# A change to a kernel

A Trainium2 kernel in raw Bass. Each change is traced through the code before it is run; then its result is given, and at the end why.

## The inputs

From the reference program:

~~~python
D_MODEL = 1024
BATCH = 1
SEQ = 512
DEPTH = 1
MIX_WIDTH = D_MODEL
SGU_WIDTH = MIX_WIDTH // 2
SGU_HEADS = 4
SGU_HEAD_DIM = SGU_WIDTH // SGU_HEADS
SGU_CHUNK = 128
RET_WIDTH = MIX_WIDTH - SGU_WIDTH
RET_HEADS = 4
RET_HEAD_DIM = RET_WIDTH // RET_HEADS
RET_CHUNK = 128
ROPE_BASE = 10000.0
IN_WIDTH = 2 * SGU_WIDTH + 4 * RET_WIDTH
IN_SPLITS = (SGU_WIDTH, 2 * SGU_WIDTH, 2 * SGU_WIDTH + RET_WIDTH,
             2 * SGU_WIDTH + 2 * RET_WIDTH, 2 * SGU_WIDTH + 3 * RET_WIDTH)
PEER_HEADS = 8
PEER_N_KEYS = 128
PEER_N_EXPERTS = PEER_N_KEYS * PEER_N_KEYS
PEER_TOPK = 16
PEER_QUERY_DIM = 256
PEER_KEY_DIM = PEER_QUERY_DIM // 2
PEER_TOKEN_BLOCK = 128
LN_EPS = 1e-5
GN_EPS = 1e-5
DEEPNORM_ALPHA = (2.0 * DEPTH) ** 0.25
DEEPNORM_BETA = (8.0 * DEPTH) ** -0.25
kernel_name = "hybrid_sgu_retention_peer_deepnorm"
_drawn_inputs = setup_inputs
def setup_inputs(seed: int = 0) -> dict:
    key = jax.random.key(seed)
    ks = jax.random.split(key, 20)
    f32 = jnp.float32
    nrm = lambda k, shape, scale: jax.random.normal(k, shape, f32) * scale
    base_decay = jnp.asarray(np.log(2.0 ** (5.0 + np.arange(RET_HEADS)) - 1.0), f32)
    return {
        "x": jax.random.normal(ks[0], (BATCH, SEQ, D_MODEL), f32),
        "w_in": nrm(ks[1], (DEPTH, D_MODEL, IN_WIDTH), D_MODEL ** -0.5),
        "sgu_ln_w": 1.0 + nrm(ks[2], (DEPTH, SGU_WIDTH), 0.02),
        "sgu_ln_b": nrm(ks[3], (DEPTH, SGU_WIDTH), 0.02),
        "sgu_w_s": nrm(ks[4], (DEPTH, SGU_HEADS, SGU_CHUNK, SGU_CHUNK), SGU_CHUNK ** -0.5),
        "sgu_b": 1.0 + nrm(ks[5], (DEPTH, SGU_HEADS, SGU_CHUNK), 0.02),
        "ret_decay_fwd": base_decay[None] + nrm(ks[6], (DEPTH, RET_HEADS), 0.05),
        "ret_decay_bwd": base_decay[None] + nrm(ks[7], (DEPTH, RET_HEADS), 0.05),
        "ret_gn_w": 1.0 + nrm(ks[8], (DEPTH, RET_WIDTH), 0.02),
        "w_out": nrm(ks[9], (DEPTH, MIX_WIDTH, D_MODEL), DEEPNORM_BETA * MIX_WIDTH ** -0.5),
        "ln1_w": 1.0 + nrm(ks[10], (DEPTH, D_MODEL), 0.02),
        "ln1_b": nrm(ks[11], (DEPTH, D_MODEL), 0.02),
        "peer_w_q": nrm(ks[12], (DEPTH, D_MODEL, PEER_HEADS * PEER_QUERY_DIM), D_MODEL ** -0.5),
        "peer_sub_keys": nrm(ks[13], (DEPTH, PEER_HEADS, 2, PEER_N_KEYS, PEER_KEY_DIM), PEER_KEY_DIM ** -0.5),
        "peer_u": nrm(ks[14], (DEPTH, PEER_N_EXPERTS, D_MODEL), D_MODEL ** -0.5),
        "peer_v": nrm(ks[15], (DEPTH, PEER_N_EXPERTS, D_MODEL), DEEPNORM_BETA),
        "ln2_w": 1.0 + nrm(ks[16], (DEPTH, D_MODEL), 0.02),
        "ln2_b": nrm(ks[17], (DEPTH, D_MODEL), 0.02),
    }
def setup_inputs(seed=0):
    import zlib
    import numpy as np
    out = dict(_drawn_inputs(seed))
    spreads = {}
    factors = {'sgu_ln_w': 3.209,
     'sgu_ln_b': 3.275,
     'sgu_b': 3.139,
     'ret_gn_w': 3.358,
     'ln2_w': 2.855,
     'ln2_b': 2.874}
    for name, (base, spread) in spreads.items():
        noise = np.random.default_rng([zlib.crc32(name.encode()), seed]).standard_normal(out[name].shape)
        drawn = base * np.exp(spread * noise) if base else spread * noise
        out[name] = __import__('jax').numpy.asarray(drawn.astype(out[name].dtype))
    for name, factor in factors.items():
        out[name] = (out[name] * factor).astype(out[name].dtype)
    return out
~~~

## The kernel

This version passes the check below. Parts that the changes do not touch are left out, as marked.

~~~python
import numpy as np
import concourse.bass as bass
from concourse import mybir
from contextlib import ExitStack
P = 128
SEQ, D = 512, 1024
NT = SEQ // P
KC = D // P
GW = 512
HEADS = 4
PH, TOPK, NK = 8, 16, 128
RING = 8
TILE0 = 4
GATHERED = 2
GUNITS = GATHERED * PH
DENSE = (NT - GATHERED) * P
HALF = NK // 2
DRING = 4
FILL = list(range(16, HALF)) + list(range(16))
HEAD_ORDER = list(range(TILE0, PH)) + list(range(TILE0))
ALPHA = 2.0 ** 0.25
EPS = 1e-5
SCALE = float(P) ** -0.5
STRIP = 2 * SEQ - P
NEG = -3.0e38
GV, GU, GQ, GK, GRV, GG = range(6)
GROUP_COL = {GV: 512, GU: 0, GQ: 1024, GK: 1536, GRV: 2048, GG: 2560}
WRING = 4
WPART = 4
def static_jobs():
    jobs = []
    def add(kind, *arg, by):
        jobs.append((kind, arg, by))
    def split(g, *parts):
        for c in parts:
            jobs.append(("split", (g, c), None))
    def transposed(t):
        add("xT", t, 0, by="dve")
        add("xT", t, 1, by="dve")
# ... lines 40 to 71 left out
    def score(h):
        for m in range(NT):
            add("score", h, m, by="dve")
# ... lines 75 to 110 left out
    after = {(0, 4): (0,), (0, 14): (1,), (0, 26): (2,), (1, 6): (8,), (1, 14): (9,), (1, 22): (10,), (1, 30): (11,)}
    for r in range(2):
        for n in range(HALF // 2):
            add("act", r, n, by="act")
            for u in after.get((r, n), ()):
                jobs.append(("gelu", (u,), None))
        if r == 0:
            jobs.append(("gates", (), None))
            add("selT", 0, by="act")
            add("selT", 1, by="act")
        for n in range(DENSE // 8):
            add("gate", r, n, by="dve")
        for u in range(3, 8) if r == 0 else range(12, GUNITS):
# ... lines 124 to 128 left out
    for i, (kind, arg, by) in enumerate(jobs):
        if kind in ("split", "norm", "scale", "gelu", "gates", "expert"):
# ... lines 131 to 153 left out
def layer(nc, x, w_in, sgu_ln_w, sgu_ln_b, sgu_w_s, sgu_b, decay_fwd, decay_bwd, gn_w, w_out, ln1_w, ln1_b,
          w_q, sub_keys, peer_u, peer_v, ln2_w, ln2_b, rope, u_blocks, out):
    f32, i32 = mybir.dt.float32, mybir.dt.int32
    u32 = mybir.dt.uint32
    f32r = mybir.dt.float32r
    ALU, ACT = mybir.AluOpType, mybir.ActivationFunctionType
    AX = mybir.AxisListType
    JOBS, USED, FRONT = static_jobs()
    BANK = {(kind,) + arg: (b, n) for kind, arg, _, b, n in JOBS}
    ctx = ExitStack()
    with ctx:
        def sb(name, shape, dt=f32):
            return ctx.enter_context(nc.sbuf_tensor(name, shape, dt))
        def sem(name):
            return ctx.enter_context(nc.semaphore(name))
        def parts(name, shape):
            with nc.sbuf_tensor(name, shape, f32r) as view:
                return view
# ... lines 172 to 175 left out
        urow = [rows[:, s, :] for s in range(RING)]
        vrow = [rows[:, RING + s, :] for s in range(RING)]
        xlo = parts("x_lo", [P, NT * D])[:, :].rearrange("p (t k n) -> p t k n", t=NT, k=KC)
        xh = sb("xh", [P, NT * D])
        xhi = parts("x_hi", [P, KC * SEQ])[:, :].rearrange("p (k n) -> p k n", k=KC)
        xT = sb("xT", [P, KC, SEQ])
        def w_lo(g):
            return wparts[:, 2 * (g % 2), :, :]
        def w_hi(g):
            return wparts[:, 2 * (g % 2) + 1, :, :]
        def w_full(g):
            return wring[:, 2 * (g % 2), :, :]
# ... lines 188 to 192 left out
        S = pool_mem[:, 0:8192]
# ... lines 194 to 197 left out
        X = pool_mem[:, 4096:20480].rearrange("p (i n) -> p i n", i=HALF)
        lnp2 = S[:, 0:2048].rearrange("p (a n) -> p a n", a=2)
        S4 = S.rearrange("p (t q n) -> p t q n", t=NT, q=2 * PH)
        rv = S[:, 0:2048].rearrange("p (t n) -> p t n", t=NT)
        gate = S[:, 2048:4096].rearrange("p (t n) -> p t n", t=NT)
# ... lines 203 to 211 left out
        acc_rows = [y[:, t * D:(t + 1) * D] for t in range(GATHERED)]
# ... lines 213 to 222 left out
        ohj = y[:, 3072:4096].rearrange("p (b t n) -> p b t n", b=2, t=4)
        ohi = sb("ohi", [P, 2, 4, HALF])
        work = sb("work", [P, 768])
        ident = sb("ident", [P, P])
        iota = sb("iota", [P, NK])
# ... lines 228 to 231 left out
        top = sb("top", [P, 2, TOPK])
        topi = sb("topi", [P, 2, TOPK], u32)
        topf = sb("topf", [P, 2, TOPK])
        pos = sb("pos", [P, TOPK], u32)
        posab = sb("posab", [P, 2, TOPK], u32)
        posf = sb("posf", [P, 2, TOPK])
        pick = sb("pick", [P, 2, TOPK])
        best = sb("best", [P, GUNITS, TOPK])
        idx = sb("idx", [P, GUNITS, TOPK], i32)
        negmax = sb("negmax", [P, GUNITS])
        esum = sb("esum", [P, GUNITS])
        rsum = sb("rsum", [P, GUNITS])
        dots = sb("dots", [P, GUNITS, TOPK])
        wgt = sb("wgt", [P, GUNITS, TOPK])
        sel = sb("sel", [P, 2, 2, PH, TOPK])
        bestd = sb("bestd", [P, 2 * PH, TOPK])
        gated = sb("gated", [P, 2 * PH, TOPK])
        dsum = sb("dsum", [P, 2 * PH])
        selT = sb("selT", [P, 3, DENSE])
        ps = ctx.enter_context(nc.psum_tensor("ps", [P, 8, 512], f32))
        acc = [ps[:, 2 * k:2 * k + 2, :].rearrange("p a n -> p (a n)") for k in range(2)]
        full = [sem(f"bank_full{b}") for b in range(8)]
        free = [sem(f"bank_free{b}") for b in range(8)]
# ... lines 255 to 280 left out
        s_idx = sem("indices_ready")
        s_u = [sem(f"urow_gathered{s}") for s in range(RING)]
        s_v = [sem(f"vrow_gathered{s}") for s in range(RING)]
        s_dot, s_gel, s_vadd = sem("dots_done"), sem("gelu_ready"), sem("vrows_added")
# ... lines 285 to 287 left out
        s_gates, s_selT = sem("gates_ready"), sem("selT_ready")
        s_oh, s_ohd = sem("onehot_ready"), sem("onehot_used")
        s_act, s_wgtd = sem("dense_gelu_ready"), sem("dense_weights_ready")
# ... lines 291 to 297 left out
        def w_low(engine, g, c):
            ks = slice(c * KC // WPART, (c + 1) * KC // WPART)
            return engine.tensor_tensor(w_lo(g)[:, ks, :], w_full(g)[:, ks, :], w_hi(g)[:, ks, :].bitcast(f32),
                                        ALU.subtract)
# ... lines 302 to 304 left out
            def load_group(g, parts=range(WPART)):
                if g >= 2:
                    sp.wait_ge(s_wdone, g - 1)
                c0, n = GROUP_COL[g], KC // WPART
                for c in parts:
                    sp.dma_start(w_full(g)[:, c * n:(c + 1) * n, :], w_in3[:, c * n:(c + 1) * n, c0:c0 + GW]
                                 ).then_inc(s_w[g % 2][c], 16)
            def load_x(t):
                sp.dma_start(xh[:, t * D:(t + 1) * D], x[0, t * P:(t + 1) * P, :]).then_inc(s_x[t], 16)
# ... lines 314 to 372 left out
        def _(pool):
            nc.gpsimd.memset(ident[:], 0.0).then_inc(s_const, 1)
            nc.gpsimd.iota(iota[:], pattern=[[1, NK]], base=0, channel_multiplier=0,
                           allow_small_or_imprecise_dtypes=True).then_inc(s_const, 1)
            pool.wait_ge(s_const, 2)
            nc.gpsimd.affine_select(out=ident[:], in_=ident[:], compare_op=ALU.not_equal, fill=1.0, base=0,
                                    pattern=[[-1, P]], channel_multiplier=1).then_inc(s_const, 1)
            for g in range(GU, GG + 1):
                for c in range(WPART):
                    pool.wait_ge(s_whi, WPART * g + c + 1)
                    w_low(nc.gpsimd, g, c).then_inc(s_wlo, 1)
                if g == GK:
                    pool.wait_ge(s_mix, HEADS)
                    nc.gpsimd.iota(ahead, pattern=[[1, STRIP]], base=-(SEQ - P), channel_multiplier=-1,
                                   allow_small_or_imprecise_dtypes=True).then_inc(s_const, 1)
            pool.wait_ge(s_gain, 64)
            for t in range(NT):
                pool.wait_ge(s_gate, t + 1)
                nc.gpsimd.tensor_tensor(gate[:, t, :], gate[:, t, :], gains[:, 2, :], ALU.mult).then_inc(s_gg, 1)
            pool.wait_ge(s_gg, NT)
            for h in range(HEADS):
                pool.wait_ge(s_norm, h + 1)
                o = rnorm[:, h, :].rearrange("p (c n) -> p c n", c=NT)
                nc.gpsimd.tensor_tensor(o, o, gate[:, :, h * P:(h + 1) * P], ALU.mult).then_inc(s_rn, 1)
            pool.wait_ge(s_rT, HEADS)
            def gather_u(n):
                u, e = divmod(n, TOPK)
                if e == 0:
                    pool.wait_ge(s_idx, u + 1)
                if n >= RING:
                    pool.wait_ge(s_dot, n - RING + 1)
                nc.gpsimd.indirect_dma_start(urow[n % RING], None, peer_u2,
                                             bass.IndirectOffsetOnAxis(ap=idx[:, u, e:e + 1], axis=0)
                                             ).then_inc(s_u[n % RING], 16)
            def gather_v(n):
                u, e = divmod(n, TOPK)
                if n == 0:
                    pool.wait_ge(s_wdone, 8)
                if n >= RING:
                    pool.wait_ge(s_vadd, n - RING + 1)
                nc.gpsimd.indirect_dma_start(vrow[n % RING], None, peer_v2,
                                             bass.IndirectOffsetOnAxis(ap=idx[:, u, e:e + 1], axis=0)
                                             ).then_inc(s_v[n % RING], 16)
            lag = 2 * TOPK
            for n in range(GUNITS * TOPK + lag):
                if n < GUNITS * TOPK:
                    gather_u(n)
                if n >= lag:
                    gather_v(n - lag)
        @block.scalar
        def _(act):
            A = nc.scalar
            def copy(dst, src):
                return A.activation(dst, src, ACT.Copy)
            def exps(u):
                act.wait_ge(s_best, u + 1)
                A.activation(best[:, u, :], best[:, u, :], ACT.Exp, bias=negmax[:, u:u + 1],
                             accum_out=esum[:, u:u + 1]).then_inc(s_exp, 1)
            act.wait_ge(s_const, 3)
            A.activation(dots[:, 0, 0:1], ident[:, 0:1], ACT.Gelu)
            for kind, arg, by, b, n in JOBS:
# ... lines 434 to 438 left out
                if kind == "gelu":
                    u = arg[0]
                    exps(u)
                    act.wait_ge(s_dot, TOPK * (u + 1))
                    A.activation(dots[:, u, :], dots[:, u, :], ACT.Gelu).then_inc(s_gel, 1)
                    continue
                if kind == "gates":
                    act.wait_ge(s_off, 1)
                    A.activation(gated[:], gated[:], ACT.Exp).then_inc(s_dexp, 1)
                    continue
                if kind == "split":
                    g, c = arg
                    ks = slice(c * KC // WPART, (c + 1) * KC // WPART)
                    act.wait_ge(s_w[g % 2][c], 16 * (g // 2 + 1))
                    copy(w_hi(g)[:, ks, :], w_full(g)[:, ks, :]).then_inc(s_whi, 1)
                    continue
                if by != "act" and kind != "xT":
                    continue
                act.wait_ge(full[b], n + 1)
                bank = ps[:, b, :]
                bank4 = bank.rearrange("p (c n) -> p c n", c=4)
                if kind == "xT":
                    t, half = arg
                    copy(xhi[:, 4 * half:4 * half + 4, t * P:(t + 1) * P], bank4).then_inc(s_xhi, 1)
                elif kind == "gv":
                    A.activation(vln[:, arg[0], :], bank, ACT.Gelu).then_inc(free[b], 1)
                    A.drain().then_inc(s_gv, 1)
                elif kind == "wsT":
                    copy(wsT[:], bank4).then_inc(free[b], 1)
# ... lines 468 to 514 left out
                elif kind == "act":
                    r, n_ = arg
                    i = FILL[2 * n_] if r == 0 else 2 * n_
                    if i == 0 and r == 0:
                        act.wait_ge(s_chosen, 2 * PH)
                    if i == 48 and r == 0:
                        act.wait_ge(s_h, 2 * NT)
                    A.activation(X[:, i:i + 2, :], bank.rearrange("p (i n) -> p i n", i=2), ACT.Gelu
                                 ).then_inc(free[b], 1)
                    if n_ == HALF // 2 - 1:
                        A.drain().then_inc(s_act, 1)
                elif kind == "selT":
                    a = arg[0]
                    copy(selT[:, :, a * P:(a + 1) * P], bank4[:, 0:3, :]).then_inc(free[b], 1)
                    A.drain().then_inc(s_selT, 1)
            for t in range(GATHERED):
                for half in range(2):
                    act.wait_ge(s_ln2, 2 * t + half + 1)
                    c = half * 512
                    act.dma_start(out3[:, t, c:c + 512], acc_rows[t][:, c:c + 512]).then_inc(s_out, 16)
        @block.vector
        def _(dve):
            V = nc.vector
            fence = V.drain
            def rstd(var, n, post=None):
                v, r, a = nw[:, 0, 0:n], nw[:, 3, 0:n], nw[:, 1, 0:n]
                if n == 1:
# ... lines 542 to 563 left out
            def layer_norm(z, w, b, done=None, known=0):
                width = z.shape[-1]
                n = width // 512
                for i in range(known, n):
                    V.bn_stats(st[:, i, :], z[:, i * 512:(i + 1) * 512])
                fence()
                V.bn_aggr(mv[:, 0, :], st[:, 0:n, :].rearrange("p a b -> p (a b)"))
                r = rstd(mv[:, 0, 1:2], 1)
                for i in range(n):
                    c = slice(i * 512, (i + 1) * 512)
                    V.scalar_tensor_tensor(z[:, c], z[:, c], mv[:, 0, 0:1], w[:, c], ALU.subtract, ALU.mult)
                    fence()
                    last = V.scalar_tensor_tensor(z[:, c], z[:, c], r, b[:, c], ALU.mult, ALU.add)
                    if done is not None and i < n - 1:
                        last.then_inc(done, 1)
                return last
# ... lines 580 to 701 left out
            def residual(t, half):
                b, n = BANK["out", t, half]
                if half == 0:
                    dve.wait_ge(s_x[t], 32)
                dve.wait_ge(full[b], n + 1)
                z = xh[:, t * D + half * 512:t * D + half * 512 + 512]
                V.scalar_tensor_tensor(z, z, ALPHA, ps[:, b, :], ALU.mult, ALU.add).then_inc(free[b], 1)
            def first_norm(t, known=0):
                fence()
                layer_norm(xh[:, t * D:(t + 1) * D], lnp[:, 0, :], lnp[:, 1, :], s_h, known).then_inc(s_h, 1)
            def top16(src, values, index, spare):
                V.max(values[:, 0:8], src)
                fence()
                V.max_index(index[:, 0:8], values[:, 0:8], src)
                V.match_replace(spare, values[:, 0:8], src, NEG)
                fence()
                V.max(values[:, 8:16], spare)
                fence()
                V.max_index(index[:, 8:16], values[:, 8:16], spare)
            def choose(scores, values, chosen):
                eq = work[:, 0:512]
                cand = work[:, 0:256]
                spare = work[:, 512:768]
                for p in range(2):
                    top16(scores[:, p, :], top[:, p, :], topi[:, p, :], spare[:, p * NK:(p + 1) * NK])
                fence()
                V.tensor_copy(topf[:], topi[:])
                a = top[:, 0, :].unsqueeze(2).broadcast_to([P, TOPK, TOPK])
                bb = top[:, 1, :].unsqueeze(1).broadcast_to([P, TOPK, TOPK])
                V.tensor_tensor(cand.rearrange("p (a b) -> p a b", a=TOPK), a, bb, ALU.add)
                fence()
                top16(cand, values, pos[:], spare)
                fence()
                V.tensor_scalar(posab[:, 0, :], pos[:], 4, None, ALU.logical_shift_right)
                V.tensor_scalar(posab[:, 1, :], pos[:], 15, None, ALU.bitwise_and)
                fence()
                V.tensor_copy(posf[:], posab[:])
                fence()
                for p in range(2):
                    e3 = eq[:, p * 256:(p + 1) * 256].rearrange("p (k a) -> p k a", a=TOPK)
                    V.tensor_tensor(e3, posf[:, p, :].unsqueeze(2).broadcast_to([P, TOPK, TOPK]),
                                    iota[:, 0:TOPK].unsqueeze(1).broadcast_to([P, TOPK, TOPK]), ALU.is_equal)
                fence()
                for p in range(2):
                    e3 = eq[:, p * 256:(p + 1) * 256].rearrange("p (k a) -> p k a", a=TOPK)
                    V.tensor_tensor(e3, e3, topf[:, p, :].unsqueeze(1).broadcast_to([P, TOPK, TOPK]), ALU.mult)
                fence()
                V.tensor_reduce(chosen, eq.rearrange("p (q k a) -> p q k a", q=2, a=TOPK), AX.X, ALU.add)
                fence()
            def choose_gathered(u):
                t, h = divmod(u, PH)
                if t == 0 and h < TILE0:
                    dve.wait_ge(s_sc0, h + 1)
                elif t == 0:
                    dve.wait_ge(s_sc, 2 * (h - TILE0) + 2)
                else:
                    dve.wait_ge(s_sc, 2 * PH)
                choose(S4[:, t, 2 * h:2 * h + 2, :], best[:, u, :], pick[:])
                V.scalar_tensor_tensor(idx[:, u, :], pick[:, 0, :], float(NK), pick[:, 1, :],
                                       ALU.mult, ALU.add).then_inc(s_idx, 1)
                V.tensor_scalar(negmax[:, u:u + 1], best[:, u, 0:1], -1.0, None, ALU.mult).then_inc(s_best, 1)
                fence()
            def choose_dense(n):
                i, a = divmod(n, 2)
                h = HEAD_ORDER[i]
                dve.wait_ge(s_sc, 2 * i + 2)
                choose(S4[:, GATHERED + a, 2 * h:2 * h + 2, :], bestd[:, a * PH + h, :], sel[:, a, :, h, :])
                fence().then_inc(s_chosen, 1)
            def dense_offsets():
                V.tensor_tensor(gated[:], bestd[:], bestd[:, :, 0:1].broadcast_to([P, 2 * PH, TOPK]),
                                ALU.subtract).then_inc(s_off, 1)
            def dense_gates():
                dve.wait_ge(s_dexp, 1)
                V.tensor_reduce(dsum[:], gated[:], AX.X, ALU.add)
                fence()
                V.reciprocal(dsum[:], dsum[:])
                fence()
                V.tensor_tensor(gated[:], gated[:], dsum[:].unsqueeze(2).broadcast_to([P, 2 * PH, TOPK]),
                                ALU.mult).then_inc(s_gates, 1)
            def products(u, e0, e1):
                t = u // PH
                for e in range(e0, e1):
                    n = TOPK * u + e
                    dve.wait_ge(s_u[n % RING], 16 * (1 + n // RING))
                    V.tensor_tensor_reduce(out=urow[n % RING], in0=urow[n % RING], in1=xh[:, t * D:(t + 1) * D],
                                           scale=1.0, scalar=0.0, op0=ALU.mult, op1=ALU.add,
                                           accum_out=dots[:, u, e:e + 1]).then_inc(s_dot, 1)
            def weights(u):
                dve.wait_ge(s_exp, u + 1)
                V.reciprocal(rsum[:, u:u + 1], esum[:, u:u + 1])
                fence()
                dve.wait_ge(s_gel, u + 1)
                V.scalar_tensor_tensor(wgt[:, u, :], dots[:, u, :], rsum[:, u:u + 1], best[:, u, :],
                                       ALU.mult, ALU.mult)
                fence()
            def add_rows(u, e0, e1):
                t = u // PH
                if u == 0 and e0 == 0:
                    dve.wait_ge(s_y, GATHERED)
                for e in range(e0, e1):
                    n = TOPK * u + e
                    dve.wait_ge(s_v[n % RING], 16 * (1 + n // RING))
                    V.scalar_tensor_tensor(acc_rows[t], vrow[n % RING], wgt[:, u, e:e + 1], acc_rows[t],
                                           ALU.mult, ALU.add).then_inc(s_vadd, 1)
                    fence()
            def onehots(r, n, q):
                g = r * (DENSE // 8) + n
                if q == 0 and g:
                    dve.wait_ge(s_ohd, g)
                if q == 1 and g:
                    b, used_ = BANK["gate", (g - 1) // (DENSE // 8), (g - 1) % (DENSE // 8)]
                    dve.wait_ge(full[b], used_ + 1)
                t0 = 8 * n + 4 * q
                def spread(row, width):
                    return selT[:, row, t0:t0 + 4].unsqueeze(2).broadcast_to([P, 4, width])
                V.tensor_tensor(ohi[:, q], spread(0, HALF),
                                iota[:, r * HALF:(r + 1) * HALF].unsqueeze(1).broadcast_to([P, 4, HALF]),
                                ALU.is_equal)
                V.tensor_tensor(ohj[:, q], spread(1, NK), iota[:].unsqueeze(1).broadcast_to([P, 4, NK]),
                                ALU.is_equal)
                fence()
                V.tensor_tensor(ohi[:, q], ohi[:, q], spread(2, HALF), ALU.mult)
                fence().then_inc(s_oh, 1)
            def dense_weights(r, n):
                b, used_ = BANK["gate", r, n]
                dve.wait_ge(full[b], used_ + 1)
                x3 = X[:, :, 8 * n:8 * n + 8]
                V.tensor_tensor(x3, ps[:, b, :].rearrange("p (t i) -> p i t", t=8), x3, ALU.mult).then_inc(free[b], 1)
            def gate_round(r):
                if r == 0:
                    dve.wait_ge(s_selT, 2)
                for n in range(DENSE // 8):
                    onehots(r, n, 0)
                    onehots(r, n, 1)
                    if n == 1:
                        dve.wait_ge(s_act, r + 1)
                    if n:
                        dense_weights(r, n - 1)
                dense_weights(r, DENSE // 8 - 1)
                fence().then_inc(s_wgtd, 1)
            def finish(z):
                return layer_norm(z, lnp2[:, 0, :], lnp2[:, 1, :], s_ln2)
# ... lines 844 to 859 left out
            choose_gathered(1)
            chooses = [5, 5, 6]
            for u in range(GUNITS):
                products(u, 0, TOPK // 2)
                if u >= 2:
                    weights(u - 2)
                    add_rows(u - 2, 0, TOPK // 2)
                if u + 2 < GUNITS:
                    choose_gathered(u + 2)
                if u < len(chooses):
                    for n in range(sum(chooses[:u]), sum(chooses[:u + 1])):
                        choose_dense(n)
                    if u == len(chooses) - 1:
                        dense_offsets()
                products(u, TOPK // 2, TOPK)
                if u == len(chooses) - 1:
                    dense_gates()
                if u >= 2:
                    add_rows(u - 2, TOPK // 2, TOPK)
                if u == 3:
                    gate_round(0)
                if u == 11:
                    gate_round(1)
                if u == 12:
                    dve.wait_ge(s_ln, 64)
                    finish(acc_rows[0]).then_inc(s_ln2, 1)
                    fence()
            for u in range(GUNITS - 2, GUNITS):
                weights(u)
                add_rows(u, 0, TOPK)
            finish(acc_rows[1]).then_inc(s_ln2, 1)
            fence()
            dve.wait_ge(s_vdone, 1)
# ... lines 893 to 902 left out
        def _(pe):
            T = nc.tensor
            def product(dst, lhs, rhs, n):
                for i in range(n):
                    last = T.matmul(dst, lhs(i), rhs(i), start=(i == 0), stop=(i == n - 1))
                return last
# ... lines 909 to 924 left out
            def project_tokens(dst, g, t):
                return project(dst, g, t == 0, lambda x_, k: x_[:, t, k, :], lambda w_, k: w_[:, k, :])
            def group(half):
                pe.wait_ge(s_wo[half], 16)
                return wring[:, 2 + half, :, :]
            xhi4 = xhi.rearrange("p k (t n) -> p t k n", t=NT)
            def block_of(r, n):
                b_ = 2 * HALF * r + n
                pe.wait_ge(s_blk[b_ % DRING], 16 * (1 + b_ // DRING))
                return dring[b_ % DRING]
            pe.wait_ge(s_const, 3)
            for kind, arg, by, b, n in JOBS:
# ... lines 937 to 1083 left out
                elif kind == "act":
                    r, n_ = arg
                    for q in range(2):
                        cols = block_of(r, 2 * n_ + q).rearrange("p (k n) -> p k n", k=KC)
                        last = product(bank[:, q * DENSE:(q + 1) * DENSE], lambda k: cols[:, k, :],
                                       lambda k: hT[:, 1, k, :], KC)
                        T.drain().then_inc(s_blkd, 1)
                elif kind == "selT":
                    a = arg[0]
                    pe.wait_ge(s_gates, 1)
                    T.transpose(bank4[:, 0, :], sel[:, a, 0].rearrange("p h k -> p (h k)"), ident[:])
# ... lines 1095 to 1097 left out
                elif kind == "gate":
                    r, n_ = arg
                    for q in range(2):
                        pe.wait_ge(s_oh, 2 * (r * (DENSE // 8) + n_) + q + 1)
# ... lines 1102 to 1105 left out
                        if q == 0:
                            last.then_inc(s_ohd, 1)
                last.then_inc(full[b], 1)
                if kind == "query0" or (kind == "query" and arg[1] == 1):
                    T.drain().then_inc(s_wqd, 1)
                if used:
                    T.drain().then_inc(s_wdone, 1)
                if kind == "out" and arg == (NT - 1, 1):
                    T.drain().then_inc(s_wdone, 2)
# ... lines 1115 to 1117 left out
_INS = ["x", "w_in", "sgu_ln_w", "sgu_ln_b", "sgu_w_s", "sgu_b", "ret_decay_fwd", "ret_decay_bwd", "ret_gn_w",
        "w_out", "ln1_w", "ln1_b", "peer_w_q", "peer_sub_keys", "peer_u", "peer_v", "ln2_w", "ln2_b"]
def kernel(**inputs):
# ... lines 1121 to 1126 left out
    for name in _INS:
        a = _np.ascontiguousarray(inputs[name])
        arrays[f"in_{name}_dram"] = a
        args.append(nc.dram_tensor(f"in_{name}_dram", a.shape, _mybir.dt.from_np(a.dtype), kind="ExternalInput").ap())
# ... lines 1131 to 1136 left out
    args.append(nc.dram_tensor("rope_dram", table.shape, _mybir.dt.float32, kind="ExternalInput").ap())
    blocks = _np.ascontiguousarray(inputs["peer_u"][0].reshape(NK, NK, KC, P).transpose(0, 3, 2, 1))
    arrays["u_blocks_dram"] = blocks
    args.append(nc.dram_tensor("u_blocks_dram", blocks.shape, _mybir.dt.float32, kind="ExternalInput").ap())
    out = nc.dram_tensor("out_dram", (1, SEQ, D), _mybir.dt.float32, kind="ExternalOutput").ap()
# ... lines 1142 to 1145 left out
~~~

## The check

Each version is built for the chip and then run in the instruction-level simulator with its race detector on. The run must end, and the outputs must be finite and agree with the reference within bounds. A version can fail by a data race, a semaphore race, a deadlock, NaN or inf, wrong values, a read of memory that it has not written, or a refusal by the build. The simulator fills memory that was never written with NaN and refuses most reads of bytes that still belong to an earlier tile.

## Change 1, to the kernel above

~~~diff
--- before.py
+++ after.py
@@ -17,6 +17,21 @@
 HALF = NK // 2
 DRING = 4
 FILL = list(range(16, HALF)) + list(range(16))
+ROWS = GUNITS * TOPK
+GROUPS = DENSE // 8
+LAG = 2 * TOPK
+ROUND_ROW = (84, 211)
+def chosen_before(n):
+    units = []
+    if n == 0:
+        units.append(1)
+    if n % TOPK == 2 and n // TOPK + 2 < GUNITS:
+        units.append(n // TOPK + 2)
+    if n % 4 == 0 and n // 4 < DENSE // P * PH:
+        units.append(GUNITS + n // 4)
+    return units
+CHOICES = [0] + [c for n in range(ROWS) for c in chosen_before(n)]
+ORDER = {c: k for k, c in enumerate(CHOICES)}
 HEAD_ORDER = list(range(TILE0, PH)) + list(range(TILE0))
 ALPHA = 2.0 ** 0.25
 EPS = 1e-5
@@ -108,19 +123,23 @@
             add("keys", n - 1, 1, by="act")
     add("keys", PH - 1, 0, by="act")
     add("keys", PH - 1, 1, by="act")
-    after = {(0, 4): (0,), (0, 14): (1,), (0, 26): (2,), (1, 6): (8,), (1, 14): (9,), (1, 22): (10,), (1, 30): (11,)}
+    during = {(0, 2): 0, (0, 7): 1, (0, 16): 2, (0, 24): 3, (0, 30): 4, (1, 8): 10, (1, 18): 11, (1, 28): 12}
+    within = {(0, 8): 5, (0, 26): 6, (1, 14): 13, (1, 30): 14}
     for r in range(2):
         for n in range(HALF // 2):
             add("act", r, n, by="act")
-            for u in after.get((r, n), ()):
-                jobs.append(("gelu", (u,), None))
+            if (r, n) in during:
+                jobs.append(("gelu", (during[r, n],), None))
+            if (r, n) == (0, 26):
+                jobs.append(("gates", (), None))
         if r == 0:
-            jobs.append(("gates", (), None))
             add("selT", 0, by="act")
             add("selT", 1, by="act")
-        for n in range(DENSE // 8):
+        for n in range(GROUPS):
             add("gate", r, n, by="dve")
-        for u in range(3, 8) if r == 0 else range(12, GUNITS):
+            if (r, n) in within:
+                jobs.append(("gelu", (within[r, n],), None))
+        for u in (7, 8, 9) if r == 0 else (15,):
             jobs.append(("gelu", (u,), None))
         for n in range(HALF):
             jobs.append(("expert", (r, n), None))
@@ -222,7 +241,8 @@
         dring = [wr[:, :], y[:, 2048:3072], xT1[:, 0:1024], xT1[:, 1024:2048]]
         ohj = y[:, 3072:4096].rearrange("p (b t n) -> p b t n", b=2, t=4)
         ohi = sb("ohi", [P, 2, 4, HALF])
-        work = sb("work", [P, 768])
+        work = sb("work", [P, 512])
+        eq = sb("eq", [P, 512])
         ident = sb("ident", [P, P])
         iota = sb("iota", [P, NK])
         dec = sb("dec", [P, 10, 2 * HEADS])
@@ -230,10 +250,10 @@
         mv = sb("mv", [P, 8, 2])
         nw = sb("nw", [P, 4, 8])
         top = sb("top", [P, 2, TOPK])
-        topi = sb("topi", [P, 2, TOPK], u32)
+        topi = sb("topi", [P, 2, 2, TOPK], u32)
         topf = sb("topf", [P, 2, TOPK])
         pos = sb("pos", [P, TOPK], u32)
-        posab = sb("posab", [P, 2, TOPK], u32)
+        posab = sb("posab", [P, 2, 2, TOPK], u32)
         posf = sb("posf", [P, 2, TOPK])
         pick = sb("pick", [P, 2, TOPK])
         best = sb("best", [P, GUNITS, TOPK])
@@ -242,9 +262,8 @@
         esum = sb("esum", [P, GUNITS])
         rsum = sb("rsum", [P, GUNITS])
         dots = sb("dots", [P, GUNITS, TOPK])
-        wgt = sb("wgt", [P, GUNITS, TOPK])
+        wgt = sb("wgt", [P, 2, TOPK])
         sel = sb("sel", [P, 2, 2, PH, TOPK])
-        bestd = sb("bestd", [P, 2 * PH, TOPK])
         gated = sb("gated", [P, 2 * PH, TOPK])
         dsum = sb("dsum", [P, 2 * PH])
         selT = sb("selT", [P, 3, DENSE])
@@ -278,7 +297,8 @@
         s_qh, s_sc = sem("query_ready"), sem("key_scores_ready")
         s_qh0, s_sc0 = sem("query0_ready"), sem("key_scores0_ready")
         s_best, s_exp = sem("best_ready"), sem("exp_ready")
-        s_idx = sem("indices_ready")
+        s_pos, s_read = sem("positions_ready"), sem("positions_read")
+        s_tail, s_idx = sem("lookup_done"), sem("indices_ready")
         s_u = [sem(f"urow_gathered{s}") for s in range(RING)]
         s_v = [sem(f"vrow_gathered{s}") for s in range(RING)]
         s_dot, s_gel, s_vadd = sem("dots_done"), sem("gelu_ready"), sem("vrows_added")
@@ -286,7 +306,8 @@
         s_blkd = sem("block_used")
         s_chosen, s_off, s_dexp = sem("dense_chosen"), sem("offsets_ready"), sem("dense_exp_ready")
         s_gates, s_selT = sem("gates_ready"), sem("selT_ready")
-        s_oh, s_ohd = sem("onehot_ready"), sem("onehot_used")
+        s_oh, s_ohd = sem("gate_rows_ready"), sem("onehot_used")
+        s_dist, s_ohj = sem("distance_ready"), sem("onehot_ready")
         s_act, s_wgtd = sem("dense_gelu_ready"), sem("dense_weights_ready")
         s_vdone = sem("experts_added")
         s_ln2, s_out = sem("output_ready"), sem("output_stored")
@@ -413,12 +434,49 @@
                 nc.gpsimd.indirect_dma_start(vrow[n % RING], None, peer_v2,
                                              bass.IndirectOffsetOnAxis(ap=idx[:, u, e:e + 1], axis=0)
                                              ).then_inc(s_v[n % RING], 16)
-            lag = 2 * TOPK
-            for n in range(GUNITS * TOPK + lag):
-                if n < GUNITS * TOPK:
+            G = nc.gpsimd
+            def look_up(c):
+                k = ORDER[c]
+                slot = k % 2
+                pool.wait_ge(s_pos, k + 1)
+                G.tensor_copy(topf[:], topi[:, slot])
+                G.tensor_copy(posf[:], posab[:, slot])
+                G.drain().then_inc(s_read, 1)
+                e4 = eq[:, :].rearrange("p (q k a) -> p q k a", q=2, a=TOPK)
+                G.tensor_tensor(e4, posf[:].unsqueeze(3).broadcast_to([P, 2, TOPK, TOPK]),
+                                iota[:, 0:TOPK].unsqueeze(1).unsqueeze(1).broadcast_to([P, 2, TOPK, TOPK]), ALU.subtract)
+                G.drain()
+                G.tensor_scalar(eq[:, :], eq[:, :], 0.0, None, ALU.is_equal)
+                G.drain()
+                G.tensor_tensor(e4, e4, topf[:].unsqueeze(2).broadcast_to([P, 2, TOPK, TOPK]), ALU.mult)
+                for width in (8, 4, 2):
+                    G.drain()
+                    G.tensor_tensor(e4[:, :, :, 0:width], e4[:, :, :, 0:width], e4[:, :, :, width:2 * width], ALU.add)
+                G.drain()
+                if c < GUNITS:
+                    G.tensor_tensor(pick[:], e4[:, :, :, 0], e4[:, :, :, 1], ALU.add)
+                    G.drain()
+                    G.tensor_scalar(pick[:, 0, :], pick[:, 0, :], float(NK), None, ALU.mult)
+                    G.drain()
+                    G.tensor_tensor(pick[:, 0, :], pick[:, 0, :], pick[:, 1, :], ALU.add)
+                    G.drain()
+                    G.tensor_copy(idx[:, c, :], pick[:, 0, :]).then_inc(s_idx, 1)
+                else:
+                    i, a = divmod(c - GUNITS, 2)
+                    G.tensor_tensor(sel[:, a, :, HEAD_ORDER[i], :], e4[:, :, :, 0], e4[:, :, :, 1],
+                                    ALU.add).then_inc(s_tail, 1)
+            look_up(0)
+            for n in range(ROWS + LAG):
+                if n < ROWS:
                     gather_u(n)
-                if n >= lag:
-                    gather_v(n - lag)
+                if n >= LAG:
+                    gather_v(n - LAG)
+                if n == RING - 1:
+                    look_up(1)
+                if n > RING:
+                    for c in chosen_before(n - RING - 1):
+                        if c != 1:
+                            look_up(c)
         @block.scalar
         def _(act):
             A = nc.scalar
@@ -451,6 +509,22 @@
                     ks = slice(c * KC // WPART, (c + 1) * KC // WPART)
                     act.wait_ge(s_w[g % 2][c], 16 * (g // 2 + 1))
                     copy(w_hi(g)[:, ks, :], w_full(g)[:, ks, :]).then_inc(s_whi, 1)
+                    continue
+                if kind == "gate":
+                    r, n = arg
+                    g = r * GROUPS + n
+                    for q in range(2):
+                        if q == 0 and g:
+                            act.wait_ge(s_ohd, g)
+                        if q == 1 and g:
+                            b_, used_ = BANK["gate", (g - 1) // GROUPS, (g - 1) % GROUPS]
+                            act.wait_ge(full[b_], used_ + 1)
+                        for j in range(4):
+                            t = 8 * n + 4 * q + j
+                            last = A.activation(ohj[:, q, j, :], iota[:], ACT.Abs, bias=selT[:, 1, t:t + 1])
+                        last.then_inc(s_dist, 1)
+                        act.wait_ge(s_dist, 2 * g + q + 1)
+                        A.activation(ohj[:, q], ohj[:, q], ACT.Relu, bias=1.0, scale=-1.0).then_inc(s_ohj, 1)
                     continue
                 if by != "act" and kind != "xT":
                     continue
@@ -525,7 +599,9 @@
                         A.drain().then_inc(s_act, 1)
                 elif kind == "selT":
                     a = arg[0]
-                    copy(selT[:, :, a * P:(a + 1) * P], bank4[:, 0:3, :]).then_inc(free[b], 1)
+                    copy(selT[:, 0, a * P:(a + 1) * P], bank4[:, 0, :])
+                    A.activation(selT[:, 1, a * P:(a + 1) * P], bank4[:, 1, :], ACT.Copy, scale=-1.0)
+                    copy(selT[:, 2, a * P:(a + 1) * P], bank4[:, 2, :]).then_inc(free[b], 1)
                     A.drain().then_inc(s_selT, 1)
             for t in range(GATHERED):
                 for half in range(2):
@@ -718,36 +794,24 @@
                 V.max(values[:, 8:16], spare)
                 fence()
                 V.max_index(index[:, 8:16], values[:, 8:16], spare)
-            def choose(scores, values, chosen):
-                eq = work[:, 0:512]
+            def choose(scores, values, c):
                 cand = work[:, 0:256]
-                spare = work[:, 512:768]
+                spare = work[:, 256:512]
+                k = ORDER[c]
+                slot = k % 2
+                if k >= 2:
+                    dve.wait_ge(s_read, k - 1)
                 for p in range(2):
-                    top16(scores[:, p, :], top[:, p, :], topi[:, p, :], spare[:, p * NK:(p + 1) * NK])
-                fence()
-                V.tensor_copy(topf[:], topi[:])
+                    top16(scores[:, p, :], top[:, p, :], topi[:, slot, p, :], spare[:, p * NK:(p + 1) * NK])
+                fence()
                 a = top[:, 0, :].unsqueeze(2).broadcast_to([P, TOPK, TOPK])
                 bb = top[:, 1, :].unsqueeze(1).broadcast_to([P, TOPK, TOPK])
                 V.tensor_tensor(cand.rearrange("p (a b) -> p a b", a=TOPK), a, bb, ALU.add)
                 fence()
                 top16(cand, values, pos[:], spare)
                 fence()
-                V.tensor_scalar(posab[:, 0, :], pos[:], 4, None, ALU.logical_shift_right)
-                V.tensor_scalar(posab[:, 1, :], pos[:], 15, None, ALU.bitwise_and)
-                fence()
-                V.tensor_copy(posf[:], posab[:])
-                fence()
-                for p in range(2):
-                    e3 = eq[:, p * 256:(p + 1) * 256].rearrange("p (k a) -> p k a", a=TOPK)
-                    V.tensor_tensor(e3, posf[:, p, :].unsqueeze(2).broadcast_to([P, TOPK, TOPK]),
-                                    iota[:, 0:TOPK].unsqueeze(1).broadcast_to([P, TOPK, TOPK]), ALU.is_equal)
-                fence()
-                for p in range(2):
-                    e3 = eq[:, p * 256:(p + 1) * 256].rearrange("p (k a) -> p k a", a=TOPK)
-                    V.tensor_tensor(e3, e3, topf[:, p, :].unsqueeze(1).broadcast_to([P, TOPK, TOPK]), ALU.mult)
-                fence()
-                V.tensor_reduce(chosen, eq.rearrange("p (q k a) -> p q k a", q=2, a=TOPK), AX.X, ALU.add)
-                fence()
+                V.tensor_scalar(posab[:, slot, 0, :], pos[:], 4, None, ALU.logical_shift_right)
+                V.tensor_scalar(posab[:, slot, 1, :], pos[:], 15, None, ALU.bitwise_and).then_inc(s_pos, 1)
             def choose_gathered(u):
                 t, h = divmod(u, PH)
                 if t == 0 and h < TILE0:
@@ -756,19 +820,18 @@
                     dve.wait_ge(s_sc, 2 * (h - TILE0) + 2)
                 else:
                     dve.wait_ge(s_sc, 2 * PH)
-                choose(S4[:, t, 2 * h:2 * h + 2, :], best[:, u, :], pick[:])
-                V.scalar_tensor_tensor(idx[:, u, :], pick[:, 0, :], float(NK), pick[:, 1, :],
-                                       ALU.mult, ALU.add).then_inc(s_idx, 1)
+                choose(S4[:, t, 2 * h:2 * h + 2, :], best[:, u, :], u)
                 V.tensor_scalar(negmax[:, u:u + 1], best[:, u, 0:1], -1.0, None, ALU.mult).then_inc(s_best, 1)
-                fence()
             def choose_dense(n):
                 i, a = divmod(n, 2)
                 h = HEAD_ORDER[i]
                 dve.wait_ge(s_sc, 2 * i + 2)
-                choose(S4[:, GATHERED + a, 2 * h:2 * h + 2, :], bestd[:, a * PH + h, :], sel[:, a, :, h, :])
+                choose(S4[:, GATHERED + a, 2 * h:2 * h + 2, :], gated[:, a * PH + h, :], GUNITS + n)
                 fence().then_inc(s_chosen, 1)
             def dense_offsets():
-                V.tensor_tensor(gated[:], bestd[:], bestd[:, :, 0:1].broadcast_to([P, 2 * PH, TOPK]),
+                V.tensor_copy(dsum[:], gated[:, :, 0])
+                fence()
+                V.tensor_tensor(gated[:], gated[:], dsum[:].unsqueeze(2).broadcast_to([P, 2 * PH, TOPK]),
                                 ALU.subtract).then_inc(s_off, 1)
             def dense_gates():
                 dve.wait_ge(s_dexp, 1)
@@ -778,67 +841,51 @@
                 fence()
                 V.tensor_tensor(gated[:], gated[:], dsum[:].unsqueeze(2).broadcast_to([P, 2 * PH, TOPK]),
                                 ALU.mult).then_inc(s_gates, 1)
-            def products(u, e0, e1):
-                t = u // PH
-                for e in range(e0, e1):
-                    n = TOPK * u + e
-                    dve.wait_ge(s_u[n % RING], 16 * (1 + n // RING))
-                    V.tensor_tensor_reduce(out=urow[n % RING], in0=urow[n % RING], in1=xh[:, t * D:(t + 1) * D],
-                                           scale=1.0, scalar=0.0, op0=ALU.mult, op1=ALU.add,
-                                           accum_out=dots[:, u, e:e + 1]).then_inc(s_dot, 1)
+            def product_row(n):
+                u, e = divmod(n, TOPK)
+                dve.wait_ge(s_u[n % RING], 16 * (1 + n // RING))
+                V.tensor_tensor_reduce(out=urow[n % RING], in0=urow[n % RING],
+                                       in1=xh[:, u // PH * D:(u // PH + 1) * D], scale=1.0, scalar=0.0,
+                                       op0=ALU.mult, op1=ALU.add, accum_out=dots[:, u, e:e + 1]).then_inc(s_dot, 1)
             def weights(u):
                 dve.wait_ge(s_exp, u + 1)
                 V.reciprocal(rsum[:, u:u + 1], esum[:, u:u + 1])
                 fence()
                 dve.wait_ge(s_gel, u + 1)
-                V.scalar_tensor_tensor(wgt[:, u, :], dots[:, u, :], rsum[:, u:u + 1], best[:, u, :],
+                V.scalar_tensor_tensor(wgt[:, u % 2, :], dots[:, u, :], rsum[:, u:u + 1], best[:, u, :],
                                        ALU.mult, ALU.mult)
                 fence()
-            def add_rows(u, e0, e1):
+            def add_row(n):
+                u, e = divmod(n, TOPK)
                 t = u // PH
-                if u == 0 and e0 == 0:
+                if n == 0:
                     dve.wait_ge(s_y, GATHERED)
-                for e in range(e0, e1):
-                    n = TOPK * u + e
-                    dve.wait_ge(s_v[n % RING], 16 * (1 + n // RING))
-                    V.scalar_tensor_tensor(acc_rows[t], vrow[n % RING], wgt[:, u, e:e + 1], acc_rows[t],
-                                           ALU.mult, ALU.add).then_inc(s_vadd, 1)
-                    fence()
-            def onehots(r, n, q):
-                g = r * (DENSE // 8) + n
-                if q == 0 and g:
-                    dve.wait_ge(s_ohd, g)
-                if q == 1 and g:
-                    b, used_ = BANK["gate", (g - 1) // (DENSE // 8), (g - 1) % (DENSE // 8)]
-                    dve.wait_ge(full[b], used_ + 1)
-                t0 = 8 * n + 4 * q
-                def spread(row, width):
-                    return selT[:, row, t0:t0 + 4].unsqueeze(2).broadcast_to([P, 4, width])
-                V.tensor_tensor(ohi[:, q], spread(0, HALF),
-                                iota[:, r * HALF:(r + 1) * HALF].unsqueeze(1).broadcast_to([P, 4, HALF]),
-                                ALU.is_equal)
-                V.tensor_tensor(ohj[:, q], spread(1, NK), iota[:].unsqueeze(1).broadcast_to([P, 4, NK]),
-                                ALU.is_equal)
-                fence()
-                V.tensor_tensor(ohi[:, q], ohi[:, q], spread(2, HALF), ALU.mult)
-                fence().then_inc(s_oh, 1)
+                if e == 0:
+                    weights(u)
+                dve.wait_ge(s_v[n % RING], 16 * (1 + n // RING))
+                V.scalar_tensor_tensor(acc_rows[t], vrow[n % RING], wgt[:, u % 2, e:e + 1], acc_rows[t],
+                                       ALU.mult, ALU.add).then_inc(s_vadd, 1)
+                fence()
+            def gate_rows(r, n):
+                g = r * GROUPS + n
+                for q in range(2):
+                    if q == 0 and g:
+                        dve.wait_ge(s_ohd, g)
+                    if q == 1 and g:
+                        b, used_ = BANK["gate", (g - 1) // GROUPS, (g - 1) % GROUPS]
+                        dve.wait_ge(full[b], used_ + 1)
+                    for j in range(4):
+                        t = 8 * n + 4 * q + j
+                        V.tensor_scalar(ohi[:, q, j, :], iota[:, r * HALF:(r + 1) * HALF], selT[:, 0, t:t + 1],
+                                        selT[:, 2, t:t + 1], ALU.is_equal, ALU.mult)
+                    fence().then_inc(s_oh, 1)
             def dense_weights(r, n):
                 b, used_ = BANK["gate", r, n]
                 dve.wait_ge(full[b], used_ + 1)
+                if n == 0:
+                    dve.wait_ge(s_act, r + 1)
                 x3 = X[:, :, 8 * n:8 * n + 8]
                 V.tensor_tensor(x3, ps[:, b, :].rearrange("p (t i) -> p i t", t=8), x3, ALU.mult).then_inc(free[b], 1)
-            def gate_round(r):
-                if r == 0:
-                    dve.wait_ge(s_selT, 2)
-                for n in range(DENSE // 8):
-                    onehots(r, n, 0)
-                    onehots(r, n, 1)
-                    if n == 1:
-                        dve.wait_ge(s_act, r + 1)
-                    if n:
-                        dense_weights(r, n - 1)
-                dense_weights(r, DENSE // 8 - 1)
-                fence().then_inc(s_wgtd, 1)
             def finish(z):
                 return layer_norm(z, lnp2[:, 0, :], lnp2[:, 1, :], s_ln2)
             dve.wait_ge(s_ln, 32)
@@ -857,36 +904,34 @@
             residual(3, 0)
             residual(3, 1)
             first_norm(3)
-            choose_gathered(1)
-            chooses = [5, 5, 6]
-            for u in range(GUNITS):
-                products(u, 0, TOPK // 2)
-                if u >= 2:
-                    weights(u - 2)
-                    add_rows(u - 2, 0, TOPK // 2)
-                if u + 2 < GUNITS:
-                    choose_gathered(u + 2)
-                if u < len(chooses):
-                    for n in range(sum(chooses[:u]), sum(chooses[:u + 1])):
-                        choose_dense(n)
-                    if u == len(chooses) - 1:
-                        dense_offsets()
-                products(u, TOPK // 2, TOPK)
-                if u == len(chooses) - 1:
+            for n in range(ROWS + LAG):
+                for c in chosen_before(n) if n < ROWS else ():
+                    if c < GUNITS:
+                        choose_gathered(c)
+                    else:
+                        choose_dense(c - GUNITS)
+                if n == 64:
+                    dense_offsets()
+                if n == 68:
                     dense_gates()
-                if u >= 2:
-                    add_rows(u - 2, TOPK // 2, TOPK)
-                if u == 3:
-                    gate_round(0)
-                if u == 11:
-                    gate_round(1)
-                if u == 12:
+                for r in range(2):
+                    g = n - ROUND_ROW[r]
+                    if g == 0 and r == 0:
+                        dve.wait_ge(s_selT, 2)
+                    if 0 <= g < GROUPS:
+                        gate_rows(r, g)
+                    if 0 < g <= GROUPS:
+                        dense_weights(r, g - 1)
+                    if g == GROUPS:
+                        fence().then_inc(s_wgtd, 1)
+                if n < ROWS:
+                    product_row(n)
+                if n >= LAG:
+                    add_row(n - LAG)
+                if n == PH * TOPK + LAG:
                     dve.wait_ge(s_ln, 64)
                     finish(acc_rows[0]).then_inc(s_ln2, 1)
                     fence()
-            for u in range(GUNITS - 2, GUNITS):
-                weights(u)
-                add_rows(u, 0, TOPK)
             finish(acc_rows[1]).then_inc(s_ln2, 1)
             fence()
             dve.wait_ge(s_vdone, 1)
@@ -1091,6 +1136,7 @@
                 elif kind == "selT":
                     a = arg[0]
                     pe.wait_ge(s_gates, 1)
+                    pe.wait_ge(s_tail, 2 * PH)
                     T.transpose(bank4[:, 0, :], sel[:, a, 0].rearrange("p h k -> p (h k)"), ident[:])
                     T.transpose(bank4[:, 1, :], sel[:, a, 1].rearrange("p h k -> p (h k)"), ident[:])
                     last = T.transpose(bank4[:, 2, :], gated[:, a * PH:(a + 1) * PH, :].rearrange("p h k -> p (h k)"),
@@ -1098,7 +1144,8 @@
                 elif kind == "gate":
                     r, n_ = arg
                     for q in range(2):
-                        pe.wait_ge(s_oh, 2 * (r * (DENSE // 8) + n_) + q + 1)
+                        pe.wait_ge(s_oh, 2 * (r * GROUPS + n_) + q + 1)
+                        pe.wait_ge(s_ohj, 2 * (r * GROUPS + n_) + q + 1)
                         for j in range(4):
                             t = 4 * q + j
                             last = T.matmul(bank[:, t * HALF:(t + 1) * HALF], ohj[:, q, j, :], ohi[:, q, j, :],
~~~

### Trace

1. The hunks in order.
- Constants: ROWS = 256, GROUPS = 256/8 = 32, LAG = 32, ROUND_ROW = (84, 211), and the orders CHOICES and ORDER.
- `static_jobs`: "gelu" and "gates" jobs move among the "act" and "gate" jobs.
- Buffers: `work` shrinks, `eq` is new, `topi` and `posab` get two slots, `wgt` shrinks to two, `bestd` goes.
- Semaphores: `s_pos`, `s_read`, `s_tail`, `s_dist`, `s_ohj` are new, and `s_idx` passes to Pool.
- Pool: `look_up` runs between gathers.
- ACT: a "gate" branch builds `ohj`; selT row 1 is negated.
- DVE: `choose` ends at `posab`; the main loop goes row by row, with gate rows inside it.
- PE: two more waits, on `s_tail` and `s_ohj`.

2. Space. Bytes per partition: work -1024, eq +2048, topi +128, posab +128, wgt -(14·64) = -896, bestd -1024. The net is -640, so nothing grows.

3. Do Pool and DVE agree on the choice order? CHOICES starts 0, then n=0 gives 1 and 16, n=2 gives 2, n=4 gives 17, n=8 gives 18, n=12 gives 19, n=16 gives 20, n=18 gives 3. Pool runs `look_up(0)`, then `look_up(1)` at step 7, 16 at step 9, 2 at step 11, 17 at step 13. The orders match. The last dense choice, 31, falls at n=60 and is looked up at Pool step 69.

4. Can the two-slot handshake lock? `choose` number k waits `s_read >= k-1`, so it needs lookup k-2. For k=4 (17, DVE step 4) this is lookup 16 at Pool step 9, after `gather_u(9)`, which needs `s_dot >= 2`; four products are done by then. For k=5 (18, step 8) it is lookup 2 at Pool step 11, which needs `s_dot >= 4`; eight are done. In general the lookup of a choice from step m needs `s_dot >= m+2`, and choice k-2 lies at least four steps back from k=4 on. Once `gather_v` runs, Pool step m+9 needs `s_vadd >= m-30`, which DVE step m+1 gives. No cycle here.

5. Are indices ready for gathers? Unit u is looked up at Pool step 16u-21 for u>=2, and `gather_u(16u)` waits `s_idx >= u+1` at step 16u. Unit 1 is looked up at step 7, before step 16. The increment sits on the copy that writes `idx`.

6. Does Pool overwrite its own temporaries too early? The last instruction of a lookup reads `e4` undrained, but the next lookup drains after `topf` and `posf` before it writes `eq`. The previous reads of those two are drained inside the previous lookup. `posab` is written by two instructions with the increment on the second only. The Trainium skill gives VectorE's queue as strict FIFO; the slot is refilled only after `s_read`, which a drain posts.

7. The `gated` reuse: dense choice values go straight into `gated`, and `s_chosen` rises after each fence. `dense_offsets` at n=64 follows all sixteen choices; it copies the maximum column to `dsum`, fences, then subtracts in place. ACT's Exp waits `s_off`, and `dense_gates` waits `s_dexp`. The selT transposes wait for `s_gates` and `s_tail >= 16`, which covers `sel`.

8. ACT jobs in the first "act" round against DVE. Gelu 3 at (0,24) needs `s_dot >= 64`, reached at DVE step 63, whose `add_row(31)` needs only unit 1. `act` at n_=24 (i=0) waits `s_chosen` 16, reached at step 60. "gates" after (0,26) waits `s_off`, step 64, whose `add_row(32)` comes later and uses unit 2, already activated at (0,16). Gelu 4 at (0,30) needs 80, step 79, whose `add_row(47)` is unit 2. selT then completes, and DVE waits for it at step 84. All of this can proceed.

9. Values of the new one-hot: Abs of iota + (-j), then `Relu` with scale -1 and bias 1, gives 1 at equality and 0 at other integers. Between them stands `act.wait_ge(s_dist, 2 * g + q + 1)`, and ACT's selT writes are drained before gate jobs. Sound.

10. Question: can the gelu jobs placed among the gate jobs hold back gates that DVE needs first? `within` puts gelu 5 after gate (0,8). On ACT, `act.wait_ge(s_dot, TOPK * (u + 1))` with u=5 asks for 96, and `product_row(95)`, in DVE step 95, supplies the 96th increment. Within a DVE step, `gate_rows(r, g)` and `dense_weights(r, g - 1)` precede `product_row(n)`.

11. Run it. Step 84 has g=0. Step 93 has g=9: `dve.wait_ge(s_ohd, 9)` needs q=0 of gates 0 to 8 on PE, all of whose `ohj` ACT has built. The q=1 wait on the full bank of gate 8 is also met. `dense_weights(0, 8)` and `product_row(93)` run, so `s_dot` = 94.

12. Step 94 has g=10: `dve.wait_ge(s_ohd, g)` asks for 10. `s_ohd` rises once per gate, at `if q == 0: last.then_inc(s_ohd, 1)`, so the tenth comes from gate 9. PE before it runs `pe.wait_ge(s_ohj, 2 * (r * GROUPS + n_) + q + 1)`, 19 for gate 9. Only ACT's gate 9 branch posts the 19th `s_ohj`; gates 0 to 8 post 18. That job stands behind gelu 5 in ACT's list. ACT waits for `s_dot` 96 with the count at 94, DVE waits for `s_ohd` 10, PE waits for `s_ohj` 19. Is there another producer? `s_dot` and `s_ohj` have one printed site each, and neither can advance.

13. The job list's final pass in `static_jobs` is partly left out. The printed ACT loop walks JOBS in its order, and the printed appends put gelu 5 directly between gates 8 and 9; nothing printed reorders them.

14. Other placements for comparison. Gelu 6 after (0,26) needs 112, step 111, g=27, which needs gate 26: just met. Gelu 13 after (1,14) needs 224, step 223, g=12, which needs gate 11: met. Gelu 14 after (1,30) needs 240, step 239, g=28, needing gate 27: met. Only gelu 5 comes two gates too early.

15. Weighing. Handshakes, buffers and values close. The three-way cycle of step 12 does not depend on timing, since every wait in it is fixed by program order. The expected failure is a hang in the first gate round, with ACT, DVE and PE each waiting on the next.

Verdict before the run: it deadlocks (chance of passing: 4 in 100).

### Result

The version deadlocked.

~~~text
DeadlockException: Deadlock detected!
simulate(): machine quiescent with 37 timeline(s) still parked — deadlock:
  core 0 I-11267: parked on SemWait { wait: SyncWait { sync_type: semaphore, id: 211, ant_name: Some("onehot_ready"), wait_mode: sem_ge_imm, wait_value: Some(19), wait_reg: None }, receive_overhead_ns: 29 }
  core 0 I-1854: parked on SemWait { wait: SyncWait { sync_type: semaphore, id: 195, ant_name: Some("dots_done"), wait_mode: sem_ge_imm, wait_value: Some(95), wait_reg: None }, receive_overhead_ns: 8 }
  core 0 I-260: parked on SemWait { wait: SyncWait { sync_type: semaphore, id: 202, ant_name: Some("block_used"), wait_mode: sem_ge_imm, wait_value: Some(65), wait_reg: None }, receive_overhead_ns: 0 }
  core 0 I-3944: parked on SemWait { wait: SyncWait { sync_type: semaphore, id: 195, ant_name: Some("dots_done"), wait_mode: sem_ge_imm, wait_value: Some(96), wait_reg: None }, receive_overhead_ns: 8 }
[cut]
~~~

## Trying a fix

Step 12 found this: the message's `onehot_ready` 19 is PE's wait for gate 9, and `dots_done` 96 is ACT's gelu 5 ahead of it. The `dots_done` 95 wait is Pool's `gather_u(102)`. Gelu 5 must follow gate 10, which DVE needs before `product_row(95)`.

~~~diff
--- before.py
+++ after.py
@@ -125,5 +125,5 @@
     add("keys", PH - 1, 1, by="act")
     during = {(0, 2): 0, (0, 7): 1, (0, 16): 2, (0, 24): 3, (0, 30): 4, (1, 8): 10, (1, 18): 11, (1, 28): 12}
-    within = {(0, 8): 5, (0, 26): 6, (1, 14): 13, (1, 30): 14}
+    within = {(0, 10): 5, (0, 26): 6, (1, 14): 13, (1, 30): 14}
     for r in range(2):
         for n in range(HALF // 2):
~~~

At step 95, g is 11, so DVE needs gates through 10, all now ahead of gelu 5. The count then reaches 96, long before `weights(5)` at step 112. Gelu 6, 13 and 14 already meet their limits. Memory and semaphore totals stay put. The remaining risk is a race or wrong value in the later gate rounds, or a left-out wait, that the hang hid. Chance of passing: 77 in 100.

The patched version passed the check.

The pass confirms that the order with gelu 5 behind gate 10 ends with right values in the simulator; the patched version was not run on a chip. The patch cures the fault and adds no wait. It gives up only the earlier place of gelu 5, and gate 10 is the last gate that step 95 needs, so no gate of slack is left. Raising `ROUND_ROW[0]` to 86 would be another place to mend, which no run tested.

## Why change 1 failed

The rule comes from the code: each engine executes its waits in order, so a wait must not stand ahead of a job that its own producer needs first. Before the change, ACT skipped the "gate" jobs, DVE built both one-hots, and `gate_round` ran between whole units of products, so each round needed only gelus whose products DVE had already finished: units 0 to 2 for the first round, and units up to 11 for the second. A chip would hang too; the Trainium skill's page "Debugging Trainium Hangs" lists unsatisfiable semaphore waits as a cause.

The trace in hindsight. Step 12 decided it, and the pass of the patched version bears it out. One sentence is loose: step 6 says that the last instruction of a lookup reads `e4`, which holds only for the dense choices, since a gathered lookup ends with the copy from `pick`; the conclusion stands, because the next lookup drains before it writes `pick`. Step 14's counts hold on recounting: gelu 5 came two gates too early, and gelu 6 had exactly no slack, yet passed where it stood. Step 13 rested on the partly left-out `static_jobs`; the parked waits agree with its reading. Step 6 closed `posab` on the strict FIFO with the increment on the second write only; the patched version keeps those lines, so the check accepted them, which settles nothing about the chip.

To carry over. When waiting jobs are interleaved into one engine's list while another engine's loop is re-timed row by row, compute for each wait the producer's step and which later jobs of the waiting engine that step already needs.
